# A change to a kernel

A Trainium2 kernel in raw Bass. Each change is traced through the code before it is run; then its result is given, and at the end why.

## The inputs

From the reference program:

~~~python
D_MODEL = 1024
BATCH = 1
SEQ = 1024
DEPTH = 2
HEAD_DIM = 64
RET_HEADS = 8
NSA_HEADS = 8
NSA_KV_GROUPS = 2
NSA_GROUP_SIZE = NSA_HEADS // NSA_KV_GROUPS
RET_W = RET_HEADS * HEAD_DIM
NSA_W = NSA_HEADS * HEAD_DIM
NSA_KV_W = NSA_KV_GROUPS * HEAD_DIM
N_BRANCHES = 3
EVEN_IN_W = 4 * RET_W + NSA_W + 2 * N_BRANCHES * NSA_KV_W + NSA_HEADS * N_BRANCHES
RET_CHUNK = 128
CMP_STRIDE = 16
CMP_BLOCK = 2 * CMP_STRIDE
CMP_HIDDEN = 128
SEL_BLOCK = 64
TOP_N = 8
WINDOW = 256
NSA_QBLOCK = 64
CONV_WIDTH = 3
N_GROUPS = 4
EXPERTS_PER_GROUP = 8
N_EXPERTS = N_GROUPS * EXPERTS_PER_GROUP
TOP_K_IN_GROUP = 2
D_EXPERT = 256
MOE_ROW_BLOCK = 256
N_EVEN = (DEPTH + 1) // 2
N_ODD = DEPTH // 2
RMS_EPS = 1e-6
NEG_INF = -1e30
F32 = jnp.float32
kernel_name = "hybrid_retention_nsa_shortconv_hmoe"
_drawn_inputs = setup_inputs
def setup_inputs(seed: int = 0) -> dict:
    key = jax.random.key(seed)
    k = jax.random.split(key, 24)
    nrm = lambda kk, shape, sc: jax.random.normal(kk, shape, F32) * sc
    d = HEAD_DIM
    return {
        "x": nrm(k[0], (BATCH, SEQ, D_MODEL), 1.0),
        "mix_norm_g": 1.0 + nrm(k[1], (DEPTH, D_MODEL), 0.02),
        "ffn_norm_g": 1.0 + nrm(k[2], (DEPTH, D_MODEL), 0.02),
        "ev_w_in": nrm(k[3], (N_EVEN, D_MODEL, EVEN_IN_W), D_MODEL ** -0.5),
        "ev_cmp_pe": nrm(k[4], (N_EVEN, 2, CMP_BLOCK, d), 0.1),
        "ev_w_cmp1": nrm(k[5], (N_EVEN, 2, CMP_BLOCK * d, CMP_HIDDEN), (CMP_BLOCK * d) ** -0.5),
        "ev_w_cmp2": nrm(k[6], (N_EVEN, 2, CMP_HIDDEN, d), CMP_HIDDEN ** -0.5),
        "ev_q_norm_g": 1.0 + nrm(k[7], (N_EVEN, d), 0.02),
        "ev_k_norm_g": 1.0 + nrm(k[8], (N_EVEN, N_BRANCHES, d), 0.02),
        "ev_ret_norm_g": 1.0 + nrm(k[9], (N_EVEN, d), 0.02),
        "ev_w_out": nrm(k[10], (N_EVEN, RET_W + NSA_W, D_MODEL), (RET_W + NSA_W) ** -0.5),
        "od_w_in": nrm(k[11], (N_ODD, D_MODEL, 3 * D_MODEL), D_MODEL ** -0.5),
        "od_conv_w": nrm(k[12], (N_ODD, CONV_WIDTH, D_MODEL), CONV_WIDTH ** -0.5),
        "od_conv_b": nrm(k[13], (N_ODD, D_MODEL), 0.01),
        "od_w_out": nrm(k[14], (N_ODD, D_MODEL, D_MODEL), D_MODEL ** -0.5),
        "moe_wg_group": nrm(k[15], (DEPTH, D_MODEL, N_GROUPS), D_MODEL ** -0.5),
        "moe_bg_group": nrm(k[16], (DEPTH, N_GROUPS), 0.01),
        "moe_wg_expert": nrm(k[17], (DEPTH, D_MODEL, N_EXPERTS), D_MODEL ** -0.5),
        "moe_bg_expert": nrm(k[18], (DEPTH, N_EXPERTS), 0.01),
        "moe_w_gate": nrm(k[19], (DEPTH, N_EXPERTS, D_MODEL, D_EXPERT), D_MODEL ** -0.5),
        "moe_w_up": nrm(k[20], (DEPTH, N_EXPERTS, D_MODEL, D_EXPERT), D_MODEL ** -0.5),
        "moe_w_down": nrm(k[21], (DEPTH, N_EXPERTS, D_EXPERT, D_MODEL), D_EXPERT ** -0.5),
    }
def setup_inputs(seed=0):
    import zlib
    import numpy as np
    out = dict(_drawn_inputs(seed))
    spreads = {}
    factors = {'ev_q_norm_g': 3.473, 'ev_k_norm_g': 3.525, 'od_conv_b': 3.837, 'moe_bg_group': 3.819}
    for name, (base, spread) in spreads.items():
        noise = np.random.default_rng([zlib.crc32(name.encode()), seed]).standard_normal(out[name].shape)
        drawn = base * np.exp(spread * noise) if base else spread * noise
        out[name] = __import__('jax').numpy.asarray(drawn.astype(out[name].dtype))
    for name, factor in factors.items():
        out[name] = (out[name] * factor).astype(out[name].dtype)
    return out
~~~

## The kernel

This version passes the check below. Parts that the changes do not touch are left out, as marked.

~~~python
import numpy as np
import concourse.bass as bass
from concourse import mybir
from contextlib import ExitStack
F32 = mybir.dt.float32
F32R = mybir.dt.float32r
BF16 = mybir.dt.bfloat16
I32 = mybir.dt.int32
ALU = mybir.AluOpType
ACT = mybir.ActivationFunctionType
X = mybir.AxisListType.X
ds = bass.ds
P = 128
S = 1024
# ... lines 15 to 17 left out
HD = 64
RH = 8
NH = 8
G = 2
R = NH // G
RET_W = RH * HD
NSA_W = NH * HD
KV_W = G * HD
N_BRANCH = 3
# ... lines 27 to 32 left out
NC_ = S // CMP_STRIDE
# ... lines 34 to 42 left out
COLS = 512
class Pool_:
# ... lines 45 to 59 left out
    def sb(self, name, shape, dt=F32):
        return self.ctx.enter_context(self.nc.sbuf_tensor(f"{self.name}_{name}", shape, dt))
    def ps(self, name, shape, dt=F32):
        return self.ctx.enter_context(self.nc.psum_tensor(f"{self.name}_{name}", shape, dt))
    def sem(self, name):
        self.used.append(self.nc.alloc_semaphore(f"{self.name}_{name}"))
        return self.used[-1]
    def sems(self, name, n=2):
        return [self.sem(f"{name}{j}") for j in range(n)]
def row_of(vec, n=P):
    return bass.AP(tensor=vec.tensor, offset=vec.offset, ap=[[0, n]] + [list(x) for x in vec.ap])
def warm_up(pe, bank, a, b, n=18):
    for _ in range(n):
        pe.matmul(bank, a, b, start=True, stop=True)
def norm_transpose(nc, name, src, ident, xT_hi, xT_lo=None, gain=None, xn_dram=None, mix=None):
    U = 4
    with Pool_(nc, name) as m:
        xin = m.sb("xin", [P, U, D])
        ps_t = m.ps("ps_t", [P, U, KT, P])
        loaded, mixed, stored = m.sems("loaded", U), m.sems("mixed", U), m.sems("stored", U)
        summed, root_ready, normed = m.sems("summed", U), m.sems("root_ready", U), m.sems("normed", U)
        transposed, hi_ready, lo_ready = m.sems("transposed", U), m.sems("hi_ready", U), m.sems("lo_ready", U)
        gain_loaded = m.sem("gain_loaded")
        apart = m.sem("apart")
        if gain is not None:
# ... lines 85 to 90 left out
            eps_ready = m.sem("eps_ready")
# ... lines 92 to 96 left out
        with nc.Block() as block:
            @block.sync
            def _(sp):
                if gain is not None:
                    sp.dma_start(gains[:], row_of(gain)).then_inc(gain_loaded, 16)
                with sp.Fori(0, NT // U) as i:
                    for u in range(U):
# ... lines 104 to 106 left out
                        if mix is not None:
                            sp.sem_inc(apart, 1)
                            sp.wait_ge(stored[u], stores)
# ... lines 110 to 114 left out
                    for u in range(U):
                        first = sp.snap((U * i + u) * P)
                        if mix is not None:
                            sp.wait_ge(mixed[u], i + 1)
                            sp.dma_start(mix_out[ds(first, P), :], xin[:, u, :]).then_inc(stored[u], 16)
                        if xn_dram is not None:
                            sp.wait_ge(normed[u], i + 1)
                            sp.dma_start(xn_dram[ds(first, P), :], xn[:, u, :]).then_inc(stored[u], 16)
                if n_stores:
                    for u in range(U):
                        sp.wait_ge(stored[u], 16 * n_stores * (NT // U))
            @block.scalar
            def _(act):
                if gain is not None:
                    act.wait_ge(eps_ready, 1)
                with act.Fori(0, NT // U) as i:
                    if gain is not None:
                        for u in range(U):
                            if mix is None:
                                act.wait_ge(loaded[u], 16 * i + 16)
                            else:
                                act.wait_ge(mixed[u], i + 1)
                            act.wait_ge(transposed[u], i)
                            if xn_dram is not None:
                                act.wait_ge(stored[u], 16 * n_stores * i)
# ... lines 140 to 150 left out
            def _(dve):
# ... lines 152 to 154 left out
                with dve.Fori(0, NT // U) as i:
                    for u in range(U):
                        if mix is not None:
                            dve.wait_ge(loaded[u], 48 * i + 48)
                            for c in range(2):
# ... lines 160 to 162 left out
                                if c == 1:
                                    last.then_inc(mixed[u], 1)
                                dve.drain()
                    for u in range(U):
                        if gain is not None:
# ... lines 168 to 170 left out
                            dve.scalar_tensor_tensor(xn[:, u, :], xin[:, u, :], rstd[:, u:u + 1], gains[:],
                                                     ALU.mult, ALU.mult).then_inc(normed[u], 1)
# ... lines 173 to 187 left out
def project(nc, name, xT_hi, xT_lo, w, width, out, residual=None):
    full = width // COLS
    with Pool_(nc, name) as m:
        raw = m.sb("raw", [P, 2, KT, COLS])
        w_hi = m.sb("w_hi", [P, 2, KT, COLS], F32R)
        w_lo = m.sb("w_lo", [P, 2, KT, COLS], F32R)
        stage = m.sb("stage", [P, 4, COLS])
        ps = m.ps("ps", [P, NT, COLS])
# ... lines 196 to 202 left out
        if residual is not None:
            res = m.sb("res", [P, 4, COLS])
        w_k = w.rearrange("(k p) n -> p k n", p=P)
        n_blocks = -(-width // COLS)
        wide = [min(COLS, width - b * COLS) for b in range(n_blocks)]
        HALF = KT // 2
        with nc.Block() as block:
            @block.sync
            def _(sp):
                for b, n in enumerate(wide):
                    if b >= 2:
                        sp.wait_ge(lo_ready[b % 2], 2 * (b // 2))
                    for c in range(2):
                        at = slice(c * HALF, (c + 1) * HALF)
                        sp.dma_start(raw[:, b % 2, at, 0:n], w_k[:, at, b * COLS:b * COLS + n]
# ... lines 218 to 220 left out
            if residual is not None:
                @block.gpsimd
                def _(pool):
                    for b, n in enumerate(wide):
                        for t in range(NT):
                            if (b, t) >= (0, 4):
                                pool.wait_ge(tile_out[(t + 4) % NT], b + (t >= 4))
                            pool.dma_start(res[:, t % 4, 0:n], residual[t * P:(t + 1) * P, b * COLS:b * COLS + n]
                                           ).then_inc(res_loaded[t % 4], 16)
            @block.scalar
            def _(act):
# ... lines 232 to 240 left out
                for b, n in enumerate(wide):
                    if b + 1 < n_blocks:
                        high(b + 1)
                    for t in range(NT):
                        act.wait_ge(tile_out[t], b + 1)
                        act.dma_start(out[t * P:(t + 1) * P, b * COLS:b * COLS + n], stage[:, t % 4, 0:n]
                                      ).then_inc(stage_stored[t % 4], 16)
            @block.vector
            def _(dve):
# ... lines 250 to 257 left out
                for b, n in enumerate(wide):
                    for t in range(NT):
# ... lines 260 to 267 left out
                        if residual is None:
                            last = dve.tensor_copy(stage[:, t % 4, 0:n], ps[:, t, 0:n])
                        else:
                            dve.wait_ge(res_loaded[t % 4], 16 * (2 * b + t // 4 + 1))
                            last = dve.tensor_tensor(stage[:, t % 4, 0:n], ps[:, t, 0:n], res[:, t % 4, 0:n], ALU.add)
                        last.then_inc(tile_out[t], 1)
            @block.tensor
            def _(pe):
                def body(u, i, n):
                    for t in range(NT):
                        pe.wait_ge(tile_out[t], 2 * i + u)
                        at = slice(t * P, (t + 1) * P)
                        for k in range(KT):
                            if t == 0 and k % HALF == 0:
                                pe.wait_ge(lo_ready[u], 2 * i + k // HALF + 1)
                            for j, (a, w_part) in enumerate(((xT_hi, w_hi), (xT_hi, w_lo), (xT_lo, w_hi))):
                                last = pe.matmul(ps[:, t, 0:n], a[:, k, at], w_part[:, u, k, 0:n],
                                                 start=(k == 0 and j == 0), stop=(k == KT - 1 and j == 2))
                        last.then_inc(product_ready[t] if t < NT - 1 else last_product[u], 1)
                with pe.Fori(0, full // 2) as i:
                    for u in range(2):
                        body(u, i, COLS)
# ... lines 290 to 308 left out
def route(nc, name, xT, w_group, b_group, w_expert, b_expert, table, gates, most, weights, cst):
    NL = NG + NE
    with Pool_(nc, name) as m:
# ... lines 312 to 317 left out
        both = m.sb("both", [P, NT, NE])
# ... lines 319 to 326 left out
        ps_l = m.ps("ps_l", [P, NT, 64])
        ps_c = m.ps("ps_c", [P, 2, NT, NE])
        loaded, logits, shifted, exps = m.sem("loaded"), m.sem("logits"), m.sem("shifted"), m.sem("exps")
        chosen_ready, counted, dest_ready = m.sem("chosen_ready"), m.sem("counted"), m.sem("dest_ready")
        filled, cleared, scattered = m.sem("filled"), m.sem("cleared"), m.sem("scattered")
        top, gsum, best, second, e2, den, inv = (small[:, j, :] for j in range(7))
        with nc.Block() as block:
# ... lines 334 to 376 left out
            def _(dve):
                def one_hot(out, values, maximum, iota, v, n):
                    wide = [P, NT, n]
                    dve.tensor_tensor(v[:], values, maximum.unsqueeze(2).to_broadcast(wide), ALU.is_equal)
                    dve.drain()
                    dve.scalar_tensor_tensor(v[:], v[:], -64.0, iota.unsqueeze(1).to_broadcast(wide), ALU.mult, ALU.add)
# ... lines 383 to 385 left out
                    dve.tensor_tensor(out, v[:], inv.unsqueeze(2).to_broadcast(wide), ALU.is_equal)
# ... lines 387 to 389 left out
                dve.tensor_tensor(lg[:], ps_l[:, :, 0:NL], bias[:].unsqueeze(1).to_broadcast([P, NT, NL]), ALU.add)
# ... lines 391 to 393 left out
                dve.tensor_tensor(t4[:], lg[:, :, 0:NG], top.unsqueeze(2).to_broadcast([P, NT, NG]), ALU.subtract
                                  ).then_inc(shifted, 1)
                one_hot(v4[:], lg[:, :, 0:NG], top, cst.iota[:, 0:NG], v4, NG)
                dve.tensor_scalar(v4[:], v4[:], -1.0, -NEG, ALU.add, ALU.mult)
                dve.drain()
                dve.tensor_tensor(em[:].rearrange("p t (g e) -> p t g e", g=NG),
                                  lg[:, :, NG:NL].rearrange("p t (g e) -> p t g e", g=NG),
                                  v4[:].unsqueeze(3).to_broadcast([P, NT, NG, EPG]), ALU.add)
# ... lines 402 to 405 left out
                dve.scalar_tensor_tensor(em[:], chosen[:, 0, :, :], 2 * NEG, em[:], ALU.mult, ALU.add)
# ... lines 407 to 411 left out
                dve.tensor_tensor(both[:], chosen[:, 0, :, :], chosen[:, 1, :, :], ALU.add).then_inc(chosen_ready, 1)
                dve.wait_ge(exps, 2)
                dve.tensor_reduce(gsum, e4[:], X, ALU.add)
                dve.drain()
                dve.scalar_tensor_tensor(inv, e2, 1.0, gsum, ALU.add, ALU.mult)
                dve.drain()
                dve.reciprocal(gates[:, 0:NT], inv)
                dve.drain()
                dve.tensor_tensor(gates[:, NT:2 * NT], e2, gates[:, 0:NT], ALU.mult)
                dve.memset(run[:, 0, :], 0.0)
                dve.wait_ge(counted, 1)
                for t in range(NT):
                    dve.drain()
                    dve.tensor_tensor(run[:, t + 1, :], run[:, t, :], ps_c[:, 1, t, :], ALU.add)
                dve.drain()
                dve.tensor_tensor(pos[:], ps_c[:, 0, :, :], run[:, 0:NT, :], ALU.add)
                dve.tensor_reduce(most_f[:], run[:, NT, :], X, ALU.max)
                dve.drain()
                dve.scalar_tensor_tensor(pos[:], cst.iota[:, 0:NE].unsqueeze(1).to_broadcast([P, NT, NE]),
                                         float(CAP), pos[:], ALU.mult, ALU.add)
                dve.tensor_copy(most[:], most_f[:])
                dve.drain()
                for c in range(2):
                    dve.tensor_tensor(v32[:], chosen[:, c, :, :], pos[:], ALU.mult)
                    dve.drain()
                    dve.tensor_reduce(dest_f[:, c, :], v32[:], X, ALU.add)
                    dve.drain()
                dve.tensor_copy(dest[:], dest_f[:]).then_inc(dest_ready, 1)
def experts(nc, name, xn_dram, weights, table, slots, most, ident):
    U, B = 8, EXPERT_BUFFERS
    STEPS = NE // U
    with Pool_(nc, name) as m:
# ... lines 444 to 450 left out
        ps_x = m.ps("ps_x", [P, KT, P])
        ps_h = m.ps("ps_h", [P, 2, 2 * DE])
        ps_t = m.ps("ps_t", [P, 2, 2 * P])
        ps_y = m.ps("ps_y", [P, D])
# ... lines 455 to 460 left out
        cleared = m.sem("cleared")
        apart = m.sem("apart")
# ... lines 463 to 472 left out
        with nc.Block() as block:
# ... lines 474 to 534 left out
            def _(pe):
# ... lines 536 to 555 left out
                def down(n, u):
# ... lines 557 to 559 left out
                    for half in range(D // COLS):
                        for k in range(DE // P):
                            last = pe.matmul(ps_y[:, half * COLS:(half + 1) * COLS], hidT[:, u % B, k, :],
                                             w_d[:, u % B, k, half * COLS:(half + 1) * COLS],
# ... lines 564 to 578 left out
            def _(act):
# ... lines 580 to 583 left out
                def gate(n, u):
# ... lines 585 to 587 left out
                def body(n):
                    x_out(n, 0)
                    for u in range(U):
                        gate(n, u)
# ... lines 592 to 595 left out
            def _(dve):
                dve.memset(xg[:], 0.0).then_inc(cleared, 1)
                def product(n, u):
                    dve.wait_ge(silu_ready[u % B], uses(n, u) + 1)
                    dve.wait_ge(h_turned[u % B], uses(n, u))
                    dve.tensor_tensor(hid[:, u % B, :], silu[:, u % B, :], ps_h[:, u % 2, DE:2 * DE], ALU.mult
# ... lines 602 to 632 left out
def gated_conv(nc, name, xT_hi, xT_lo, w, conv_w, conv_b, zT_hi, zT_lo):
    PARTS = (1, 2, 0)
    with Pool_(nc, name) as m:
# ... lines 636 to 644 left out
        ps = m.ps("ps", [P, 3, S])
        raw_loaded, hi_ready, lo_ready = m.sems("raw_loaded", 3), m.sems("hi_ready", 3), m.sems("lo_ready", 3)
        product, taps_loaded = m.sems("product", 3), m.sem("taps_loaded")
        apart = m.sem("apart")
        c_out, u_ready, z_ready, z_hi, z_lo = (m.sem(n) for n in ("c_out", "u_ready", "z_ready", "z_hi", "z_lo"))
        w_k = w.rearrange("(k p) n -> p k n", p=P)
        with nc.Block() as block:
# ... lines 652 to 665 left out
            def _(act):
# ... lines 667 to 670 left out
                def body(i, more):
# ... lines 672 to 675 left out
                    act.activation(c_sb[:], ps[:, 0, :], ACT.Copy).then_inc(c_out, 1)
# ... lines 677 to 679 left out
                    act.activation(zT_hi[:, ds(i, 1), :], z_sb[:].unsqueeze(1), ACT.Copy).then_inc(z_hi, 1)
# ... lines 681 to 685 left out
            def _(dve):
# ... lines 687 to 690 left out
                def body(i, more):
# ... lines 692 to 695 left out
                    dve.tensor_tensor(u_sb[:, 2:S + 2], c_sb[:], ps[:, 1, :], ALU.mult).then_inc(u_ready, 1)
                    dve.drain()
                    dve.tensor_scalar(y_sb[:], u_sb[:, 2:S + 2], taps[:, ds(i, 1), 2], bias[:, ds(i, 1)], ALU.mult, ALU.add)
                    dve.drain()
                    for j in (1, 0):
                        dve.scalar_tensor_tensor(y_sb[:], u_sb[:, j:S + j], taps[:, ds(i, 1), j], y_sb[:], ALU.mult, ALU.add)
# ... lines 702 to 706 left out
                    dve.tensor_tensor(z_sb[:], y_sb[:], ps[:, 2, :], ALU.mult).then_inc(z_ready, 1)
                    dve.wait_ge(z_hi, i + 1)
                    dve.tensor_tensor(zT_lo[:, ds(i, 1), :], z_sb[:].unsqueeze(1), zT_hi[:, ds(i, 1), :].bitcast(F32),
# ... lines 710 to 717 left out
            def _(pe):
                with pe.Fori(0, KT) as i:
                    for j in range(3):
                        pe.wait_ge(lo_ready[j], i + 1)
                        pe.wait_ge((c_out, u_ready, z_ready)[j], i)
                        for half in range(S // COLS):
                            at = slice(half * COLS, (half + 1) * COLS)
                            for k in range(KT):
                                for q, (w_part, x_part) in enumerate(((w_hi, xT_hi), (w_hi, xT_lo), (w_lo, xT_hi))):
                                    last = pe.matmul(ps[:, j, at], w_part[:, j, k, :], x_part[:, k, at],
# ... lines 728 to 744 left out
def retention_and_rows(nc, name, proj, ret_gain, q_gain, k_gains, cst, con, keep, y_out):
# ... lines 746 to 750 left out
    with Pool_(nc, name) as m:
# ... lines 752 to 758 left out
        nq = m.sb("nq", [P, 2, NSA_W])
        kv = m.sb("kv", [P, NT, 2 * KV_W])
        gate = m.sb("gate", [P, NT, RET_W])
# ... lines 762 to 769 left out
        n_sq = m.sb("n_sq", [P, NSA_W + 2 * KV_W])
# ... lines 771 to 778 left out
        ps_t = m.ps("ps_t", [P, 2, PAIRS, P])
        ps_s = m.ps("ps_s", [P, 2, PAIRS, P])
        ps_y = m.ps("ps_y", [P, 2, COLS])
        ps_kv = m.ps("ps_kv", [P, 2 * PAIRS, HD])
        ps_n = m.ps("ps_n", [P, ROUND, P])
        const_loaded, rows_loaded, gate_loaded = m.sem("const_loaded"), m.sems("rows_loaded"), m.sem("gate_loaded")
        keys_loaded, pool_loaded, rest_loaded = m.sem("keys_loaded"), m.sem("pool_loaded"), m.sem("rest_loaded")
        turned, T_ready, qd_ready, kd_ready = (m.sem(n) for n in ("turned", "T_ready", "qd_ready", "kd_ready"))
        scored, decayed, y_taken = (m.sem(n) for n in ("scored", "decayed", "y_taken"))
        y_ready = m.sems("y_ready")
        kv_ready, state_ready, eps_ready = m.sem("kv_ready"), m.sem("state_ready"), m.sem("eps_ready")
        y_summed, y_rooted, silus, gated = (m.sem(n) for n in ("y_summed", "y_rooted", "silus", "gated"))
        y_done, stored = m.sem("y_done"), m.sems("stored")
        n_squared, n_summed, n_rooted, rows_added, n_ready = (
            m.sem(n) for n in ("n_squared", "n_summed", "n_rooted", "rows_added", "n_ready"))
        n_turned, n_taken = m.sem("n_turned"), m.sem("n_taken")
        apart = m.sem("apart")
# ... lines 796 to 802 left out
        with nc.Block() as block:
            @block.sync
            def _(sp):
# ... lines 806 to 821 left out
                sp.dma_start(keep.gate[:], tiled[:, :, C_NG:IN_W]).then_inc(rest_loaded, 16)
# ... lines 823 to 827 left out
                def store(c, row, u):
                    sp.wait_ge(y_done, c + 1)
                    sp.dma_start(y_out[ds(row, P), 0:RET_W], y[:, u, :]).then_inc(stored[u], 16)
# ... lines 831 to 839 left out
                for u in range(2):
                    sp.wait_ge(stored[u], 16 * (NT // 2))
                sp.wait_ge(rest_loaded, 16 * 10)
            @block.gpsimd
            def _(pool):
                pool.tensor_copy(keep.ident_b[:], cst.ident[:])
                pool.wait_ge(silus, 1)
                heads = gate[:].rearrange("p t (h d) -> p (t h) d", d=HD)
                pool.tensor_tensor(heads, heads, ret_gains[:].unsqueeze(1).to_broadcast([P, NT * RH, HD]), ALU.mult
# ... lines 849 to 857 left out
            def _(act):
# ... lines 859 to 863 left out
                act.dma_start(gate[:], tiled[:, :, C_GATE:C_NQ]).then_inc(gate_loaded, 16)
                act.wait_ge(eps_ready, 1)
                act.wait_ge(keys_loaded, 16 * 5)
                def ahead(c, i, v):
                    act.wait_ge(rows_loaded[v], 32 * i + 32)
                    act.activation(n_sq[:, 0:NSA_W], nq[:, v, :], ACT.Square)
                    act.activation(n_sq[:, NSA_W:NSA_W + 2 * KV_W].unsqueeze(1), kv[:, ds(c, 1), :], ACT.Square
# ... lines 871 to 874 left out
                    act.activation(qa[:, v, :, HD:QR].unsqueeze(1), q_rows[:, ds(c, 1), :, :], ACT.Copy
# ... lines 876 to 886 left out
                def body(i, u, more):
# ... lines 888 to 892 left out
                    act.wait_ge(stored[u], 16 * i)
# ... lines 894 to 903 left out
                act.activation(gate[:], gate[:], ACT.Silu).then_inc(silus, 1)
                chunks(act, body)
            @block.vector
            def _(dve):
# ... lines 908 to 910 left out
                def sums(c):
                    dve.wait_ge(n_squared, c + 1)
                    dve.tensor_reduce(n_ssq[:], n_sq[:].rearrange("p (h d) -> p h d", d=HD), X, ALU.add).then_inc(n_summed, 1)
                def apply(c, v):
                    dve.wait_ge(n_rooted, c + 1)
                    dve.reciprocal(n_r[:], n_root[:])
                    dve.drain()
                    dve.tensor_scalar(n_r[:, 0:NH], n_r[:, 0:NH], HD ** -0.5, None, ALU.mult)
# ... lines 919 to 921 left out
                    dve.tensor_tensor(q, nq[:, v, :].rearrange("p (h d) -> p h d", d=HD),
                                      n_r[:, 0:NH].unsqueeze(2).to_broadcast([P, NH, HD]), ALU.mult)
                    dve.tensor_tensor(ka[:, v, :, :].unsqueeze(1),
                                      kv[:, ds(c, 1), :].rearrange("p t (h d) -> p t h d", d=HD),
                                      n_r[:, NH:NH + NK].unsqueeze(1).unsqueeze(3).to_broadcast([P, 1, NK, HD]), ALU.mult)
                    dve.drain()
                    dve.tensor_tensor(q, q, gains[:, 0, :].unsqueeze(1).to_broadcast([P, NH, HD]), ALU.mult)
                    k4 = ka[:, v, :, :].rearrange("p (b g) d -> p b g d", b=2)
                    dve.tensor_tensor(k4, k4, gains[:, 1:3, :].unsqueeze(2).to_broadcast([P, 2, G, HD]), ALU.mult
                                      ).then_inc(n_ready, 1)
                def body(i, u, more):
# ... lines 933 to 935 left out
                    dve.tensor_tensor(kd[:].rearrange("p (h d) -> p h d", d=HD),
                                      qkv[:, u, RET_W:2 * RET_W].rearrange("p (h d) -> p h d", d=HD),
                                      k_decay[:].unsqueeze(2).to_broadcast([P, RH, HD]), ALU.mult).then_inc(kd_ready, 1)
                    dve.wait_ge(T_ready, c + 1)
                    dve.wait_ge(y_ready[1 - u], i + u)
                    dve.tensor_tensor(qdT[:], qkT[:, u, 0, :, :], q_decay[:], ALU.mult).then_inc(qd_ready, 1)
                    dve.wait_ge(scored, c + 1)
                    dve.tensor_tensor(scores[:], ps_s[:], decay[:], ALU.mult).then_inc(decayed, 1)
# ... lines 944 to 951 left out
                    dve.tensor_tensor(state[:], state[:], c_decay[:].unsqueeze(2).to_broadcast([P, PAIRS, HD]), ALU.mult)
                    dve.drain()
                    dve.tensor_tensor(state[:], state[:], ps_kv[:, 0:PAIRS, :], ALU.add).then_inc(state_ready, 1)
                    dve.wait_ge(y_taken, c + 1)
                    dve.tensor_reduce(y_ssq[:], y_sq[:].rearrange("p (h d) -> p h d", d=HD), X, ALU.add
                                      ).then_inc(y_summed, 1)
                    dve.wait_ge(y_rooted, c + 1)
                    dve.reciprocal(y_r[:], y_root[:])
                    dve.drain()
                    y_h = y[:, u, :].rearrange("p (h d) -> p h d", d=HD)
                    dve.tensor_tensor(y_h, y_h, y_r[:].unsqueeze(2).to_broadcast([P, RH, HD]), ALU.mult)
                    dve.drain()
                    dve.wait_ge(gated, 1)
                    dve.tensor_tensor(y[:, u, :].unsqueeze(1), y[:, u, :].unsqueeze(1), gate[:, ds(c, 1), :], ALU.mult
# ... lines 966 to 1029 left out
def sparse_prepare(nc, name, k_gains, pe, w1, w2, cst, keep):
    with Pool_(nc, name) as m:
        eps = m.sb("eps", [P, 1])
        with Pool_(nc, name + "C") as s:
# ... lines 1034 to 1043 left out
            ps_x = s.ps("ps_x", [P, G, S])
            ps_h = s.ps("ps_h", [P, G, NC_])
            ps_k = s.ps("ps_k", [P, G, HD])
            ps_t = s.ps("ps_t", [HD, G, NC_])
            w_loaded, x_turned, xb_ready, h_done, hid_ready = (
                s.sem(n) for n in ("w_loaded", "x_turned", "xb_ready", "h_done", "hid_ready"))
            k_done, k_sq, k_sum, k_root, k_ready, k_turned, v_done, v_taken = (
                s.sem(n) for n in ("k_done", "k_sq", "k_sum", "k_root", "k_ready", "k_turned", "v_done", "v_taken"))
            with nc.Block() as block:
# ... lines 1053 to 1093 left out
                def _(act):
                    for j in range(2):
                        act.wait_ge(h_done, j + 1)
                        act.activation(hid[:], ps_h[:].unsqueeze(2).to_broadcast([P, G, 2, NC_]), ACT.Gelu_apprx_tanh).then_inc(hid_ready, 1)
# ... lines 1098 to 1103 left out
                def _(dve):
# ... lines 1105 to 1109 left out
                    for j in range(2):
# ... lines 1111 to 1113 left out
                        for a in range(2):
                            rows, n = slice(a * HD, (a + 1) * HD), NC_ - a
                            for g in range(G):
                                last = dve.tensor_tensor(
                                    xb[rows, :, g, 0:n],
                                    ps_x[rows, g, a * L:S].rearrange("p (n l) -> p l n", l=L),
                                    peT[rows, j, :].unsqueeze(2).to_broadcast([HD, L, n]), ALU.add)
                        last.then_inc(xb_ready, 1)
                        if j == 0:
                            dve.wait_ge(k_sq, 1)
                            dve.tensor_reduce(kss[:], ksq[:], X, ALU.add).then_inc(k_sum, 1)
                            dve.wait_ge(k_root, 1)
                            dve.reciprocal(kss[:], kss[:])
                            dve.drain()
                            dve.tensor_tensor(kc[:], ps_k[0:NC_, :, :], kss[:].unsqueeze(2).to_broadcast([NC_, G, HD]), ALU.mult)
                            dve.drain()
                            dve.tensor_tensor(kc[:], kc[:], gains[0:NC_, :].unsqueeze(1).to_broadcast([NC_, G, HD]), ALU.mult
# ... lines 1131 to 1139 left out
    with Pool_(nc, name + "S") as s:
# ... lines 1141 to 1148 left out
        scored, shifted, exped, prob_ready, picked = (
            s.sem(n) for n in ("scored", "shifted", "exped", "prob_ready", "picked"))
        with Pool_(nc, name + "S1") as b1:
            ps = b1.ps("ps", [P, NT, NH, NC_])
            with nc.Block() as block:
                @block.tensor
                def _(pe_):
                    for t in range(NT):
                        c_mask = keep.masks[:, 2 * P + t * NC_:2 * P + (t + 1) * NC_]
                        for h in range(NH):
                            pe_.matmul(ps[:, t, h, :], keep.ident_b[:], c_mask, start=True, stop=False)
                            last = pe_.matmul(ps[:, t, h, :], keep.qT[0:QR, t * NH + h, :], keep.kcT[0:QR, h // R, :],
# ... lines 1161 to 1170 left out
                def _(dve):
                    n = BATCH * NH
                    def shift(b):
                        at = slice(b * BATCH, (b + 1) * BATCH)
                        m_b = mx[:, b * n:(b + 1) * n]
                        src = ps[:, at, :, :].rearrange("p t h n -> p (t h) n")
# ... lines 1177 to 1181 left out
                        dve.tensor_tensor(pc[:, at, :, :].rearrange("p t h n -> p (t h) n"), src,
                                          m_b.unsqueeze(2).to_broadcast([P, n, NC_]), ALU.subtract).then_inc(shifted, 1)
                    def select(b):
# ... lines 1185 to 1188 left out
                        dve.tensor_reduce(m_b, p_b, X, ALU.add)
# ... lines 1190 to 1192 left out
                        dve.reciprocal(m_b, m_b)
                        dve.drain()
                        dve.tensor_tensor(p_b, p_b, m_b.unsqueeze(2).to_broadcast([P, n, NC_]), ALU.mult
                                          ).then_inc(prob_ready, 1)
                        dve.drain()
                        dve.tensor_reduce(hs[:, at, :, :].rearrange("p t g n -> p (t g) n"),
                                          pc[:, at, :, :].rearrange("p t (g r) n -> p (t g) n r", g=G), X, ALU.add)
# ... lines 1200 to 1202 left out
                        dve.tensor_reduce(i_b, h_b.rearrange("p a (j i) -> p a j i", i=4), X, ALU.add)
                        dve.drain()
                        dve.tensor_tensor(i_b[:, :, 1:NS], i_b[:, :, 1:NS], h_b[:, :, 3:NC_ - 1:4], ALU.add)
                        dve.drain()
                        dve.tensor_tensor(imp[:, at, :, :], imp[:, at, :, :],
                                          keep.forced[:, at, :].unsqueeze(2).to_broadcast([P, BATCH, G, NS]), ALU.add)
# ... lines 1209 to 1217 left out
                        dve.tensor_scalar(bias_q[:, at, :].rearrange("p t j -> p (t j)"),
                                          left[:, pairs[0]:pairs[-1] + 1, :].rearrange("p a j -> p (a j)"),
                                          -3e38, NEG, ALU.not_equal, ALU.mult).then_inc(picked, 1)
# ... lines 1221 to 1225 left out
        with Pool_(nc, name + "S2") as b2:
            pT = b2.sb("pT", [P, 2, NH // 2, P])
            ps_sel = b2.ps("ps_sel", [G * NS, NT, P], BF16)
            ps_p = b2.ps("ps_p", [P, 2, NH // 2, P])
            ps_o = b2.ps("ps_o", [P, 2, NSA_W])
            sel_turned, p_turned, pT_ready = b2.sem("sel_turned"), b2.sems("p_turned"), b2.sems("pT_ready")
            o_done, o_taken = b2.sems("o_done"), b2.sems("o_taken")
            g_exp, g_gate = b2.sem("g_exp"), b2.sem("g_gate")
            with nc.Block() as block:
                @block.tensor
                def _(pe_):
# ... lines 1237 to 1247 left out
                    for t in range(NT):
# ... lines 1249 to 1254 left out
                        for a in range(NH // 2):
                            last = pe_.matmul(ps_o[:, u, a * P:(a + 1) * P], pT[:, u, a, :], keep.v_cmp[:, 2 * a // R, :],
# ... lines 1257 to 1259 left out
                def _(act):
                    act.activation(keep.gate[:], keep.gate[:], ACT.Exp, scale=-1.0).then_inc(g_exp, 1)
# ... lines 1262 to 1267 left out
                def _(dve):
                    dve.wait_ge(g_exp, 1)
                    dve.tensor_scalar(keep.gate[:], keep.gate[:], 1.0, None, ALU.add)
                    dve.drain()
                    dve.reciprocal(keep.gate[:], keep.gate[:])
# ... lines 1273 to 1275 left out
                    for t in range(NT):
                        dve.wait_ge(o_done[t % 2], t // 2 + 1)
                        g_cmp = keep.gate[:, t, :].rearrange("p (h b) -> p h b", b=N_BRANCH)[:, :, 0]
                        dve.tensor_tensor(keep.o[:, t, :].rearrange("p (h d) -> p h d", d=HD),
                                          ps_o[:, t % 2, :].rearrange("p (h d) -> p h d", d=HD),
                                          g_cmp.unsqueeze(2).to_broadcast([P, NH, HD]), ALU.mult).then_inc(o_taken[t % 2], 1)
                    dve.drain()
def sparse_attend(nc, name, cst, keep, y_out):
    FAR = WINDOW // P
    SELB, WINB = 0, 1
    units = []
    order = list(range(NT - 1, -1, -1))
    for t in order:
        for h in range(NH):
            units.append((t, h, SELB, 0, t + 1))
            first = max(0, t - FAR)
            units.append((t, h, WINB, first, t + 1 - first))
    PIECE = COLS // P
    pieces = [[(a, min(PIECE, n - a)) for a in range(0, n, PIECE)] for *_, n in units]
    with Pool_(nc, name) as m:
        prob = m.sb("prob", [P, 2, S])
# ... lines 1297 to 1310 stand in the diff
        with nc.Block() as block:
            @block.tensor
            def _(pe):
                def score(n):
                    t, h, b, first, tiles = units[n]
                    s, g = n % 2, h // R
                    if n >= 2:
                        pe.wait_ge(exped, n - 1)
                    for a, k in pieces[n]:
                        keys = slice((first + a) * P, (first + a + k) * P)
                        out = ps_s[:, s, a * P:(a + k) * P]
                        masks = []
                        if first + a + k == t + 1:
                            masks.append((k - 1, keep.masks[:, 0:P]))
                        if b == WINB and first == t - FAR and a == 0:
# ... lines 1326 to 1331 left out
                                      start=not masks, stop=False, skip_group_check=True)
                        last = pe.matmul(out, keep.qT[0:QR, t * NH + h, :], keep.kT[0:QR, b, g, keys],
                                         start=(b == WINB and not masks), stop=True, skip_group_check=True)
                    last.then_inc(scored, 1)
                def turn(n):
                    pe.wait_ge(exped, n + 1)
                    for j, (a, k) in enumerate(pieces[n]):
                        q = n_pieces[n] + j
                        if q >= 2:
                            pe.wait_ge(turned_out, q - 1)
                        for i in range(k):
                            last = pe.transpose(ps_t[:, q % 2, i * P:(i + 1) * P],
                                                prob[:, n % 2, (a + i) * P:(a + i + 1) * P], cst.ident[:])
                        last.then_inc(turned, 1)
# ... lines 1346 to 1356 stand in the diff
                score(0)
                score(1)
                for n in range(len(units)):
                    if n + 2 < len(units):
                        score(n + 2)
                    if n:
                        value(n - 1)
                    turn(n)
                value(len(units) - 1)
            def take(eng, copy, n, j):
                a, k = pieces[n][j]
                q = n_pieces[n] + j
                eng.wait_ge(turned, q + 1)
                if n >= 2:
                    eng.wait_ge(valued, n - 1)
                eng.wait_ge(turned_out, q)
                copy(probT[:, n % 2, a:a + k, :], ps_t[:, q % 2, 0:k * P]).then_inc(turned_out, 1)
            @block.scalar
            def _(act):
                def exps(n):
                    t, h, b, first, tiles = units[n]
                    act.wait_ge(lowest, n + 1)
# ... lines 1379 to 1385 stand in the diff
                for n in range(len(units)):
                    if n + 1 < len(units):
                        exps(n + 1)
                    if len(pieces[n]) > 1:
                        take(act, lambda o, i: act.activation(o, i, ACT.Copy), n, 1)
            @block.vector
            def _(dve):
                def maximum(n):
                    tiles = units[n][-1]
                    dve.wait_ge(scored, n + 1)
                    if n >= 4:
# ... lines 1397 to 1431 stand in the diff
    f = np.float32
    slopes = f(2) ** (f(-8) * np.arange(1, NH + 1, dtype=f) / f(NH))
    tok = np.arange(S).reshape(NT, P).T
    j = np.arange(NS)
    away = (SEL * j[None, None, :] - tok[:, :, None]).astype(f)
    rows = np.concatenate([slopes[None, None, :, None] * away[:, :, None, :],
                           np.broadcast_to(slopes[None, None, :, None], (P, NT, NH, 1))], axis=3)
    con["q_rows"] = rows.reshape(P, -1)
    def key_rows(at):
        return np.concatenate([(at[None, :] // SEL == j[:, None]), (at % SEL)[None, :] * (at < S)[None, :]], axis=0)
    con["key_rows"] = key_rows(np.arange(S))
    con["cmp_rows"] = key_rows(np.arange(NC_) * CMP_STRIDE + 2 * CMP_STRIDE - 1)
    q_block = tok[:, :, None] // SEL
    forced = (j == 0) | (j == q_block) | (j == q_block - 1)
# ... lines 1446 to 1457 left out
class Kept:
    def __init__(self, m):
        self.v = m.sb("v", [P, NT, 2, KV_W])
        self.gate = m.sb("gate", [P, NT, NH * N_BRANCH])
# ... lines 1462 to 1470 left out
        self.o = m.sb("o", [P, NT, NSA_W])
def trunk(nc, a, con, out):
    ctx = ExitStack()
    with ctx:
# ... lines 1475 to 1482 left out
        with Pool_(nc, "all", whole=True) as top:
# ... lines 1484 to 1517 left out
            with Pool_(nc, "odd") as m:
                zT_hi, zT_lo = m.sb("zT_hi", [P, KT, S], F32R), m.sb("zT_lo", [P, KT, S], F32R)
                with Pool_(nc, "oddx") as x:
                    xT_hi, xT_lo = x.sb("xT_hi", [P, KT, S], F32R), x.sb("xT_lo", [P, KT, S], F32R)
                    norm_transpose(nc, "mn1", stream[0], cst.ident, xT_hi, xT_lo, gain=a["mix_norm_g"][1, :],
                                   mix=(slots, gates, stream[1]))
# ... lines 1524 to 1528 left out
def finish(nc, name, src, slots, gates, out):
    with Pool_(nc, name) as m:
        rows = m.sb("rows", [P, NT, D])
        ya = m.sb("ya", [P, 2, 2, D])
        loaded, mixed, stored = m.sems("loaded", NT), m.sem("mixed"), m.sem("stored")
        with nc.Block() as block:
            @block.sync
            def _(sp):
                for t in range(NT):
                    sp.dma_start(rows[:, t, :], src[t * P:(t + 1) * P, :]).then_inc(loaded[t], 16)
                    if t >= 2:
                        sp.wait_ge(mixed, t - 1)
# ... lines 1541 to 1544 left out
            def _(dve):
                for t in range(NT):
                    dve.wait_ge(loaded[t], 48)
                    for c in range(2):
                        last = dve.scalar_tensor_tensor(rows[:, t, :], ya[:, t % 2, c, :],
                                                        gates[:, c * NT + t:c * NT + t + 1], rows[:, t, :], ALU.mult, ALU.add)
                        if c == 0:
                            dve.drain()
                    last.then_inc(mixed, 1)
            @block.scalar
            def _(act):
                for t in range(NT):
                    act.wait_ge(mixed, t + 1)
                    act.dma_start(out[t * P:(t + 1) * P, :], rows[:, t, :]).then_inc(stored, 16)
                act.wait_ge(stored, 16 * NT)
class Constants:
    def __init__(self, m):
        self.ident, self.ones, self.before = (m.sb(n, [P, P]) for n in ("ident", "ones", "before"))
# ... lines 1563 to 1580 left out
~~~

## The check

Each version is built for the chip and then run in the instruction-level simulator with its race detector on. The run must end, and the outputs must be finite and agree with the reference within bounds. A version can fail by a data race, a semaphore race, a deadlock, NaN or inf, wrong values, a read of memory that it has not written, or a refusal by the build. The simulator fills memory that was never written with NaN and refuses most reads of bytes that still belong to an earlier tile.

## Change 1, to the kernel above

~~~diff
--- before.py
+++ after.py
@@ -1297,14 +1297,13 @@
         probT = m.sb("probT", [P, 2, NT, P])
         low = m.sb("low", [P, 4])
         mass = m.sb("mass", [P, 2, 2, NH])
-        coef = m.sb("coef", [P, 2, NH])
-        mixed = m.sb("mixed", [P, 2, NH, HD])
+        coef = m.sb("coef", [P, 2])
         ps_s = m.ps("ps_s", [P, 2, S])
         ps_t = m.ps("ps_t", [P, 2, COLS])
-        ps_o = m.ps("ps_o", [P, 2, NSA_W])
+        ps_o = m.ps("ps_o", [P, 2, 2, COLS // 2])
         scored, lowest, exped, turned, turned_out, valued = (
             m.sem(n) for n in ("scored", "lowest", "exped", "turned", "turned_out", "valued"))
-        o_free, tile_done, stored = m.sem("o_free"), m.sem("tile_done"), m.sem("stored")
+        head_mixed, stored = m.sem("head_mixed"), m.sem("stored")
         n_pieces = [0]
         for p in pieces:
             n_pieces.append(n_pieces[-1] + len(p))
@@ -1346,11 +1345,11 @@
                 def value(n):
                     t, h, b, first, tiles = units[n]
                     pe.wait_ge(turned_out, n_pieces[n + 1])
-                    if h == 0 and b == 0 and t != order[0]:
-                        pe.wait_ge(o_free, order.index(t))
+                    if b == 0 and n >= 4:
+                        pe.wait_ge(head_mixed, n // 2 - 1)
                     g = h // R
                     for i in range(tiles):
-                        last = pe.matmul(ps_o[:, b, h * HD:(h + 1) * HD], probT[:, n % 2, i, :],
+                        last = pe.matmul(ps_o[:, h % 2, b, 0:HD], probT[:, n % 2, i, :],
                                          keep.v[:, first + i, b, g * HD:(g + 1) * HD], start=(i == 0), stop=(i == tiles - 1))
                     last.then_inc(valued, 1)
                 warm_up(pe, ps_t[:, 0, :], keep.ident_b[:], keep.masks[:, 0:COLS])
@@ -1379,7 +1378,7 @@
                     if n >= 2:
                         act.wait_ge(turned, n_pieces[n - 1])
                     if h == 0 and b == 0 and order.index(t) >= 2:
-                        act.wait_ge(o_free, order.index(t) - 1)
+                        act.wait_ge(head_mixed, NH * (order.index(t) - 1))
                     act.activation(prob[:, n % 2, 0:tiles * P], ps_s[:, n % 2, 0:tiles * P], ACT.Exp,
                                    bias=low[:, n % 4:n % 4 + 1], accum_out=mass[:, t % 2, b, h:h + 1]).then_inc(exped, 1)
                 exps(0)
@@ -1397,35 +1396,32 @@
                         dve.wait_ge(exped, n - 3)
                     dve.tensor_reduce(low[:, n % 4:n % 4 + 1], ps_s[:, n % 2, 0:tiles * P], X, ALU.max, negate=True
                                       ).then_inc(lowest, 1)
-                def mix(t):
-                    dve.wait_ge(valued, 2 * NH * (order.index(t) + 1))
-                    gate = keep.gate[:, t, :].rearrange("p (h b) -> p b h", b=N_BRANCH)[:, 1:3, :]
-                    dve.reciprocal(coef[:], mass[:, t % 2, :, :])
-                    dve.drain()
-                    dve.tensor_tensor(coef[:], coef[:], gate, ALU.mult)
-                    dve.drain()
-                    dve.tensor_tensor(mixed[:], ps_o[:].rearrange("p b (h d) -> p b h d", d=HD),
-                                      coef[:].unsqueeze(3).to_broadcast([P, 2, NH, HD]), ALU.mult).then_inc(o_free, 1)
-                    dve.drain()
+                def mix(n):
+                    t, h = units[n][:2]
+                    o_h = keep.o[:, t, h * HD:(h + 1) * HD]
+                    dve.wait_ge(valued, n + 2)
+                    dve.reciprocal(coef[:], mass[:, t % 2, :, h])
+                    dve.drain()
+                    dve.tensor_tensor(coef[:], coef[:], keep.gate[:, t, h * N_BRANCH + 1:(h + 1) * N_BRANCH], ALU.mult)
                     for b in range(2):
-                        last = dve.tensor_tensor(keep.o[:, t, :], keep.o[:, t, :],
-                                                 mixed[:, b, :, :].rearrange("p h d -> p (h d)"), ALU.add)
-                        if b:
-                            last.then_inc(tile_done, 1)
                         dve.drain()
+                        last = dve.scalar_tensor_tensor(o_h, ps_o[:, h % 2, b, 0:HD], coef[:, b:b + 1], o_h,
+                                                        ALU.mult, ALU.add)
+                    last.then_inc(head_mixed, 1)
+                    dve.drain()
                 maximum(0)
                 maximum(1)
                 for n in range(len(units)):
                     if n + 2 < len(units):
                         maximum(n + 2)
                     take(dve, lambda o, i: dve.tensor_copy(o, i), n, 0)
-                    if n and n % (2 * NH) == 0:
-                        mix(order[n // (2 * NH) - 1])
-                mix(order[-1])
+                    if n >= 2 and n % 2 == 0:
+                        mix(n - 2)
+                mix(len(units) - 2)
             @block.sync
             def _(sp):
                 for n, t in enumerate(order):
-                    sp.wait_ge(tile_done, n + 1)
+                    sp.wait_ge(head_mixed, NH * (n + 1))
                     sp.dma_start(y_out[t * P:(t + 1) * P, RET_W:RET_W + NSA_W], keep.o[:, t, :]).then_inc(stored, 16)
                 sp.wait_ge(stored, 16 * NT)
 def sparse_constants(con):
~~~

### Trace

1. Hunk by hunk.
- Allocation: `coef` shrinks to `[P, 2]` and `mixed` goes. `ps_o` becomes `[P, 2, 2, COLS // 2]`. `o_free` and `tile_done` give way to `head_mixed`.
- `value`: the PE wait becomes `head_mixed >= n // 2 - 1` for even n >= 4, and the output becomes `ps_o[:, h % 2, b, 0:HD]`.
- `exps`: the ACT wait on reuse of `mass` becomes `head_mixed >= NH * (order.index(t) - 1)`.
- `mix`: now one head per call, with two `scalar_tensor_tensor` into `keep.o`. It is called at even n >= 2 and once after the loop.
- sync: the store waits for `head_mixed >= NH * (n + 1)`.

2. PSUM space and banks. `ps_s` is 2*1024*4 = 8192 bytes (4 banks), `ps_t` is 4096 (2 banks), and `ps_o` is 2*2*256*4 = 4096 (2 banks). The sum is 16384 bytes, exactly the 8 banks. One `h % 2` slice is 2*256*4 = 2048 bytes, so head parity picks the bank, with b at columns 0 and 256. Each 64-column product stays in one bank. SBUF use falls.

3. Accumulation in a shared bank. Does the start of b=1 spoil b=0? The Trainium skill's PSUM page says that a `first_mm` matmul clears the bits of the whole bank in the quadrants written, and leaves the data. For head 0, `value(0)` runs tiles with `start=(i == 0)` to `stop=(i == tiles - 1)` and ends. `value(1)` then starts at column 256. The b=0 group receives no further matmul, so cleared bits cannot turn an add into an overwrite, and its data remain for the vector engine. Two groups are never open at once in a bank. Closed.

4. PE writes against DVE reads of a bank. Units alternate SELB, WINB per head, so head k (global) is n = 2k and 2k+1. NH = 8 is even, so `h % 2` equals k % 2 across tiles too.
- n = 0 and n = 2: first uses of banks 0 and 1; no wait is needed.
- n = 4 (head 2, bank 0): waits `head_mixed >= 1`, so head 0 is mixed.
- n = 64 (head 32, bank 0): waits 31, so heads 0 to 30 are mixed, and head 30 is the last reader of bank 0.
- n = 126 (head 63, bank 1): waits 62, so head 61 is mixed.
The odd n has no wait of its own, but follows its even n on the PE queue. The other direction: `dve.wait_ge(valued, n + 2)` for `mix(0)` is 2, so both units of head 0 are written. For `mix(126)` it is 128, the total. Matmuls complete in program order by the tensor page, and the increment is on the last matmul. While DVE reads head k, PE can go on to n = 2k+2 and 2k+3, the other bank. n = 2k+4 waits for k+1 mixes. No bank is touched by both engines at once.

5. Does `head_mixed` cover the b=0 read? The increment is on `last`, which is the b=1 instruction, and the loop puts `dve.drain()` ahead of each `scalar_tensor_tensor`. The b=0 one has finished before b=1 begins. Closed by that drain.

6. Hazards within DVE. `reciprocal` writes `coef`, drain, `tensor_tensor` rewrites it, drain (first of the loop), b=0 reads `coef[:, 0:1]` and updates `o_h`, drain, b=1 reads `coef[:, 1:2]` and `o_h`, increment, drain. Each read of `coef` as a pointer scalar, the stale case the VectorE page warns about, has a drain before it. The final drain also separates the next `reciprocal` from these reads.

7. Operand legality. `scalar_tensor_tensor(o_h, ps_o[...], coef[:, b:b+1], o_h, ...)` has one PSUM tensor input, one SBUF tensor input and an SBUF pointer scalar, all fp32 starting at partition 0. Shapes are [P, 64] throughout. The PSUM page permits one PSUM input per vector instruction. The `coef` operations are all [P, 2]: `mass[:, t % 2, :, h]` has two elements 8 apart, and the gate slice `h * 3 + 1 : h * 3 + 3` has two.

8. Are branches matched? The old code took branches 1:3 in order b = 0, 1. For h = 7 the new slice is 22:24, which is branches 1 and 2 of head 7. `mass` index b likewise. The result is o += ps_o * gate / mass for both b, the old sum in the same order. Values agree.

9. `mass` against ACT. Question: does `mix` read it while ACT overwrites? Head h reads elements h and 8+h of slot t % 2, while ACT may be writing elements of later heads h+1 and up, b*8+h'. The read's span interleaves with those elements, but no byte is shared. The same element is next written two tiles later: at idx 2 ACT waits `head_mixed >= 8`, all of tile idx 0; at idx 7 it waits 48, tiles idx 0 to 5. That wait precedes every other head of the tile on the ACT queue. The write before the read is ordered through `exped` to `turn`, then `turned`, `turned_out` and `valued`. Closed.

10. Deadlock. DVE at n = 2 does `maximum(4)`, `take(2, 0)`, then `mix(0)` waiting `valued >= 2`. `take(2, 0)` already needs `turn(2)`, which PE issues after `value(1)`, so `valued` is on its way to 2 without any further DVE act. In general `mix(n - 2)` needs `value(n - 1)`, ahead of `turn(n)`. PE at `value(4)` needs `head_mixed` 1, given in DVE trip 2, while its own `turned_out` wait needs DVE trip 4: the new wait is the weaker one. At n = 126 it needs mix 62, `mix(122)`, in trip 124, before trip 126. The last `mix(126)` needs `value(127)`, whose waits are the takes of trip 127 and earlier. ACT at `exps(32)` needs 8 mixes, `mix(14)` in DVE trip 16; ACT has by then issued its takes through unit 30. No cycle.

11. Stores. sync for tile idx 0 waits 8, the increments of its eight heads; the last waits 64, and 64 mixes occur (63 in the loop for n = 2 to 126, one after it). DVE next writes only other tiles of `keep.o`, so the DMA reads undisturbed bytes. `head_mixed` is incremented by DVE alone and every wait is a lower bound, so no different increments can meet a wait.

12. Names. `mixed`, `o_free` and `tile_done` lose their uses in the diff with their definitions; `gate` as a local goes too. Lines 1326 to 1331, inside `score`, are left out, and nothing printed there depends on the removed names.

13. Weighing. No fault was found. The riskiest new access is the DVE read of `ps_o[:, h % 2, b, 0:HD]` while PE runs ahead to later heads; `pe.wait_ge(head_mixed, n // 2 - 1)` with the parity banks closes it. A small residue lies in the interleaved read of `mass`, which is disjoint by element. The forecast is that the version passes.

Verdict before the run: it passes the check (chance of passing: 91 in 100).

### Result

The version passed the check.

## Why change 1 passed

A near version failed with a data race:

~~~text
PsumBankConflict: PSUM bank conflict (core 0): PE WRITE(att_ps_o) and the earlier DVE READ(att_ps_o) both use PSUM bank 6, partitions 0-31, and nothing orders them: the earlier instruction is DVE instruction #329 and engine PE is only synchronized with DVE instructions through #326.
[cut]
~~~

From that version to this one:

~~~diff
--- before.py
+++ after.py
@@ -1301,5 +1301,5 @@
         ps_s = m.ps("ps_s", [P, 2, S])
         ps_t = m.ps("ps_t", [P, 2, COLS])
-        ps_o = m.ps("ps_o", [P, 2, NSA_W])
+        ps_o = m.ps("ps_o", [P, 2, 2, COLS // 2])
         scored, lowest, exped, turned, turned_out, valued = (
             m.sem(n) for n in ("scored", "lowest", "exped", "turned", "turned_out", "valued"))
@@ -1346,9 +1346,9 @@
                     t, h, b, first, tiles = units[n]
                     pe.wait_ge(turned_out, n_pieces[n + 1])
-                    if b == 0 and t != order[0]:
-                        pe.wait_ge(head_mixed, n // 2 - NH + 1)
+                    if b == 0 and n >= 4:
+                        pe.wait_ge(head_mixed, n // 2 - 1)
                     g = h // R
                     for i in range(tiles):
-                        last = pe.matmul(ps_o[:, b, h * HD:(h + 1) * HD], probT[:, n % 2, i, :],
+                        last = pe.matmul(ps_o[:, h % 2, b, 0:HD], probT[:, n % 2, i, :],
                                          keep.v[:, first + i, b, g * HD:(g + 1) * HD], start=(i == 0), stop=(i == tiles - 1))
                     last.then_inc(valued, 1)
@@ -1406,5 +1406,5 @@
                     for b in range(2):
                         dve.drain()
-                        last = dve.scalar_tensor_tensor(o_h, ps_o[:, b, h * HD:(h + 1) * HD], coef[:, b:b + 1], o_h,
+                        last = dve.scalar_tensor_tensor(o_h, ps_o[:, h % 2, b, 0:HD], coef[:, b:b + 1], o_h,
                                                         ALU.mult, ALU.add)
                     last.then_inc(head_mixed, 1)
~~~

The riskiest place is the vector engine reading one head's products while PE runs ahead. In trip n, DVE takes unit n and then calls `mix(n - 2)`; that take lets `value(n)` start beside the mix. The near version put branch b in its own bank for all heads, so `value(n)` with b = 0 could write the bank that `mix(n - 2)` was reading. Its wait, `head_mixed >= n // 2 - NH + 1`, protected only the same columns one tile earlier, and the first tile had none.

The message fits: PE is synchronized through DVE #326, likely the take's `tensor_copy`, and the conflicting read is #329, likely the b = 0 `scalar_tensor_tensor`. Bank 6 is the first `ps_o` bank after 4 for `ps_s` and 2 for `ps_t`.

Here `ps_o[:, h % 2, b, 0:HD]` sends `value(n)` to the other bank. `pe.wait_ge(head_mixed, n // 2 - 1)` orders reuse two heads later, as does the take of unit n, issued after `mix(n - 4)` and its drain.

The deciding rule is the PSUM page's, and the message's: engines are kept apart by bank and quadrant, whatever the columns. The unpatched kernel shared banks by branch too, but PE waited on `o_free` per tile and DVE on `valued` for the whole tile.

On a chip. No chip run of this version is shown, and a pass in the simulator leaves that open.

The trace in hindsight. The forecast was right. Step 4 decided it, with the parity banks from step 2. One sentence in step 4 is false: "PE can go on to n = 2k+2 and 2k+3". While head k is read, PE can reach only n = 2k+2: `value(2k+3)` needs `turned_out` from the DVE take of unit 2k+3, issued after `mix(2k)` and its drain. The bank conclusion stands. The pass settles, for the simulator, the doubts on the interleaved `mass` read and on deadlock. No step rested on a left-out line.

To carry over. When a PSUM evacuation is split from whole tiles to single heads, check that the producer's next write falls in another bank or quadrant than the read in progress, or waits for that read, not merely in other columns. A wait counted for column reuse does not keep two engines apart in a bank.
